# A change to a kernel

A Trainium2 kernel in Tile. Each change is traced through the code before it is run; then its result is given, and at the end why.

## The inputs

From the reference program:

~~~python
D_MODEL = 1024
BATCH = 1
SEQ = 256
DEPTH = 1
DN_HEADS = 8
DN_HEAD_DIM = 128
DN_WIDTH = DN_HEADS * DN_HEAD_DIM
DN_CONV = 5
CHUNK = 64
SC_WIDTH = D_MODEL
SC_CONV = 3
N_BRANCH = 2
IN_SIZES = (3 * DN_WIDTH, DN_WIDTH, 2 * DN_HEADS, 2 * DN_HEADS, 3 * SC_WIDTH, N_BRANCH * D_MODEL)
IN_WIDTH = sum(IN_SIZES)
N_EXPERTS = 32
TOP_K = 4
D_FF = D_MODEL
SWIGLU_LIMIT = 7.0
SWIGLU_ALPHA = 1.702
MOE_BLOCK = 256
EPS = 1e-6
kernel_name = "hybrid_gdn_shortconv_moe_adaln_encoder"
_drawn_inputs = setup_inputs
def setup_inputs(seed: int = 0) -> dict:
    key = jax.random.key(seed)
    ks = jax.random.split(key, 24)
    nrm = lambda k, shape, s: jax.random.normal(k, shape, jnp.float32) * s
    dt = jnp.exp(jax.random.uniform(ks[6], (DEPTH, 2, DN_HEADS), jnp.float32,
                                    math.log(1e-3), math.log(1e-1)))
    return {
        "x": nrm(ks[0], (BATCH, SEQ, D_MODEL), 1.0),
        "c": nrm(ks[1], (BATCH, D_MODEL), 1.0),
        "ada_w": nrm(ks[2], (DEPTH, D_MODEL, 6 * D_MODEL), 0.5 * D_MODEL ** -0.5),
        "ada_b": nrm(ks[3], (DEPTH, 6 * D_MODEL), 0.02),
        "norm1_w": 1.0 + nrm(ks[4], (DEPTH, D_MODEL), 0.02),
        "w_in": nrm(ks[5], (DEPTH, D_MODEL, IN_WIDTH), D_MODEL ** -0.5),
        "conv_qkv_w": nrm(ks[7], (DEPTH, DN_CONV, 3 * DN_WIDTH), DN_CONV ** -0.5),
        "a_log": jnp.log(jax.random.uniform(ks[8], (DEPTH, 2, DN_HEADS), jnp.float32, 1.0, 16.0)),
        "dt_bias": dt + jnp.log(-jnp.expm1(-dt)),
        "onorm_w": 1.0 + nrm(ks[9], (DEPTH, DN_HEAD_DIM), 0.02),
        "w_up_a": nrm(ks[10], (DEPTH, DN_WIDTH, D_MODEL), DN_WIDTH ** -0.5),
        "conv_sc_w": nrm(ks[11], (DEPTH, SC_CONV, SC_WIDTH), SC_CONV ** -0.5),
        "w_out_sc": nrm(ks[12], (DEPTH, SC_WIDTH, D_MODEL), SC_WIDTH ** -0.5),
        "w_o": nrm(ks[13], (DEPTH, D_MODEL, D_MODEL), D_MODEL ** -0.5),
        "norm2_w": 1.0 + nrm(ks[14], (DEPTH, D_MODEL), 0.02),
        "router_w": nrm(ks[15], (DEPTH, D_MODEL, N_EXPERTS), D_MODEL ** -0.5),
        "router_b": nrm(ks[16], (DEPTH, N_EXPERTS), 0.01),
        "moe_w1": nrm(ks[17], (DEPTH, N_EXPERTS, D_MODEL, 2 * D_FF), D_MODEL ** -0.5),
        "moe_b1": nrm(ks[18], (DEPTH, N_EXPERTS, 2 * D_FF), 0.01),
        "moe_w2": nrm(ks[19], (DEPTH, N_EXPERTS, D_FF, D_MODEL), D_FF ** -0.5),
        "moe_b2": nrm(ks[20], (DEPTH, N_EXPERTS, D_MODEL), 0.01),
        "final_norm_w": 1.0 + nrm(ks[21], (D_MODEL,), 0.02),
    }
def setup_inputs(seed=0):
    import zlib
    import numpy as np
    out = dict(_drawn_inputs(seed))
    spreads = {}
    factors = {'norm1_w': 4.619,
     'onorm_w': 63.264,
     'norm2_w': 80.808,
     'router_b': 156.96,
     'moe_b1': 200.0,
     'moe_b2': 200.0,
     'final_norm_w': 21.367}
    for name, (base, spread) in spreads.items():
        noise = np.random.default_rng([zlib.crc32(name.encode()), seed]).standard_normal(out[name].shape)
        drawn = base * np.exp(spread * noise) if base else spread * noise
        out[name] = __import__('jax').numpy.asarray(drawn.astype(out[name].dtype))
    for name, factor in factors.items():
        out[name] = (out[name] * factor).astype(out[name].dtype)
    return out
~~~

## The kernel

This version passes the check below. Parts that the changes do not touch are left out, as marked.

~~~python
from contextlib import ExitStack
import concourse.bass as bass
import concourse.tile as tile
from concourse import mybir
from concourse.bass import ds
from concourse._compat import with_exitstack
from concourse.masks import make_identity
FT = mybir.dt.float32
FR = mybir.dt.float32r
BF = mybir.dt.bfloat16
I32 = mybir.dt.int32
AF = mybir.ActivationFunctionType
# ... lines 13 to 43 left out
def encoder_block(ctx, tc, x, c, ada_w, ada_b, norm1_w, w_in, conv_qkv_w, a_log, dt_bias, onorm_w,
# ... lines 45 to 936 left out
    moe = ctx.enter_context(tc.tile_pool(name="moe", bufs=1))
# ... lines 938 to 942 left out
    h2h = moe.tile([128, 2, D], FR, name="h2h")
    h2l = moe.tile([128, 2, D], FR, name="h2l")
# ... lines 945 to 950 left out
    iota = moe.tile([128, 128], FT, name="iota")
    io = dict(channel_multiplier=0, allow_small_or_imprecise_dtypes=True)
    G.iota(iota, pattern=[[1, 128]], base=1, **io)
    capr = moe.tile([128, NE], FT, name="capr")
# ... lines 955 to 957 left out
    tri_s = moe.tile([128, 128], FT, name="tri_s")
    G.affine_select(out=tri_s, in_=one_f, pattern=[[1, 128]], compare_op=OP.is_gt, fill=0.0,
                    base=0, channel_multiplier=-1)
    ecol = moe.tile([128, 2], FT, name="ecol")
# ... lines 962 to 964 left out
    tgt = moe.tile([128, NQ, 4], FT, name="tgt")
# ... lines 966 to 968 left out
    erow = moe.tile([128, NE], FT, name="erow")
    G.iota(erow, pattern=[[1, NE]], base=0, **io)
    j32 = moe.tile([1, NE, 8], FT, name="j32")
    G.iota(j32, pattern=[[0, NE], [32, 8]], base=0, **io)
    b1c, gtf = rbox[3], rbox[4]
    b2c = moe.tile([128, 256], FT, name="b2c")
    fw = moe.tile([128, D], FT, name="fw")
    rks = moe.tile([128, 2, 2, NE], FT, name="rks")
    perm = moe.tile([128, NE], FT, name="perm")
    pidx_i = moe.tile([1, NE], I32, name="pidx_i")
    nov = moe.tile([1, NE + 1], I32, name="nov")
    sel4 = moe.tile([128, 2, 4, NE], FT, name="sel4")
    mr = moe.tile([128, 2, NE + 4], FT, name="mr")
    nmx = moe.tile([128, 2], FT, name="nmx")
    den = moe.tile([128, 2], FT, name="den")
    ex = moe.tile([128, 2, NE], FT, name="ex")
    gat = moe.tile([128, 2, 4, NE], FT, name="gat")
    rk = moe.tile([128, 2, NE], FT, name="rk")
    cnt = moe.tile([128, 1], FT, name="cnt")
    key = moe.tile([128, 3], FT, name="key")
    keyr = moe.tile([128, NE], FT, name="keyr")
    mx = [moe.tile([128, 8], FT, name=f"mx{t}") for t in range(2)]
# ... lines 991 to 1154 left out
                order.sort(key=lambda x: x[1])
            for ff, pa in order:
                f = f0 + ff
                for j in range(4):
                    i = PE.matmul(ys[pa][j * 32:(j + 1) * 32, 0:n], aT[:, pa, f, j * 32:(j + 1) * 32],
                                  w[own[4 * pa + j] // 2][:, own[4 * pa + j] % 2, ff, :], start=f == 0, stop=f == KT - 1,
                                  tile_position=(0, 32 * j), skip_group_check=True)
                    if nf > 2:
                        pin(i)
        ysb = []
        for pa in range(2):
            y = work.tile([128, 512], FT, name="ysb", tag="ysb", bufs=2)[:, 0:n]
            V.tensor_tensor(y, ys[pa][:, 0:n], gtf[:, c0:c0 + n], op=OP.mult)
            ysb.append(y)
        combine([gt[:, 0], gt[:, 1]], ysb, c0, n)
    def route_rest():
        for t in range(2):
            V.tensor_copy(sel4[:, t, 1:4], sel4[:, t, 0:1].to_broadcast([128, 3, NE]))
        p = misc()
        PE.matmul(p[:, 0:NE], one_f, sel4[:, 0, 1], start=True, stop=False, skip_group_check=True)
        PE.matmul(p[:, 0:NE], one_f, sel4[:, 1, 1], start=False, stop=True, skip_group_check=True)
        for t in range(2):
            PE.matmul(p[:, NE:NE + 1], sel4[:, t].rearrange("p b e -> p (b e)"), one_f[:, 0:1],
                      start=t == 0, stop=t == 1, skip_group_check=True)
        V.tensor_copy(cnt, p[:, NE:NE + 1])
        V.tensor_scalar(ecol[:, 1:2], ecol[:, 0:1], 4.0, None, op0=OP.is_ge)
        V.scalar_tensor_tensor(key[:, 0:1], cnt, 32.0, ecol[:, 0:1], op0=OP.mult, op1=OP.subtract)
        V.scalar_tensor_tensor(keyr, p[:, 0:NE], 32.0, erow, op0=OP.mult, op1=OP.subtract)
        V.tensor_scalar(keyr, keyr, key[:, 0:1], None, op0=OP.is_gt)
        V.tensor_reduce(key[:, 1:2], keyr[:, 4:NE], axis=mybir.AxisListType.X, op=OP.add)
        V.tensor_tensor(key[:, 1:2], key[:, 1:2], ecol[:, 1:2], op=OP.mult)
        V.tensor_scalar(key[:, 2:3], ecol[:, 0:1], 4.0, 0.0, op0=OP.subtract, op1=OP.min)
        V.tensor_tensor(key[:, 1:2], key[:, 1:2], key[:, 2:3], op=OP.add)
        V.tensor_scalar(perm, tgt.rearrange("p q m -> p (q m)"), key[:, 1:2], None, op0=OP.is_equal)
        for t in range(2):
            A.activation(ex[:, t], lg[:, t, 0:NE], AF.Exp, bias=nmx[:, t:t + 1])
            V.scalar_tensor_tensor(ex[:, t], ex[:, t], 1.0, sel[:, t], op0=OP.mult, op1=OP.mult,
                                   accum_out=den[:, t:t + 1])
        V.reciprocal(den, den)
        for t in range(2):
            V.tensor_scalar(gat[:, t], ex[:, t, None, :].to_broadcast([128, 4, NE]), den[:, t:t + 1], None, op0=OP.mult)
        p = misc()
        for t in range(2):
            PE.transpose(p[0:NE, t * 128:(t + 1) * 128], rk[:, t], ident)
            PE.transpose(p[:, (2 + t) * 128:(3 + t) * 128], gat[:, t].rearrange("p b e -> p (b e)"), ident)
        rT = work.tile([NE, 2, 128], FT, name="rT", tag="ysb", bufs=2)
        A.copy(rT, p[0:NE, 0:256].rearrange("p (t n) -> p t n", t=2))
        gT = work.tile([128, 2, 128], FT, name="gT", tag="ysb", bufs=2)
        A.copy(gT, p[:, 256:512].rearrange("p (t n) -> p t n", t=2))
        p = misc()
        for i, src in enumerate((rT, gT)):
            for t in range(2):
                PE.matmul(p[:, (2 * i + t) * NE:(2 * i + t + 1) * NE], src[0:NE, t], perm[0:NE], start=True, stop=True)
        V.tensor_copy(rks, p[:, 0:4 * NE].rearrange("p (i t e) -> p i t e", i=2, t=2))
        p = misc()
        PE.matmul(p[0:1, 0:NE], ecol[0:NE, 0:1], perm[0:NE], start=True, stop=True)
        PE.matmul(p[0:1, NE:2 * NE], cnt[0:NE], perm[0:NE], start=True, stop=True)
        V.tensor_copy(pidx_i, p[0:1, 0:NE])
        ex1 = moe.tile([1, NE], FT, name="ex1")
        V.tensor_tensor(ex1, p[0:1, NE:2 * NE], capr[0:1], op=OP.subtract)
        no = moe.tile([1, NE, 8], FT, name="no")
        V.tensor_tensor(no, ex1[:, :, None].to_broadcast([1, NE, 8]), j32, op=OP.is_gt)
        nof = moe.tile([1, NE + 1], FT, name="nof")
        V.tensor_reduce(nof[:, 0:NE], no, axis=mybir.AxisListType.X, op=OP.add)
        V.tensor_reduce(nof[:, NE:NE + 1], nof[:, 0:NE], axis=mybir.AxisListType.X, op=OP.add)
        V.tensor_copy(nov, nof)
        for b in range(4):
            bs = slice(32 * b, 32 * b + 32)
            V.tensor_tensor(b2c[bs], b2c[bs], gtf[bs, 256 * b:256 * b + 256], op=OP.mult)
        for t in range(2):
            for b in range(4):
                p = misc()
                PE.matmul(p[:, 0:256], gT[32 * b:32 * b + 32, t], b2c[32 * b:32 * b + 32], start=True, stop=True,
                          tile_position=(32 * b, 0), skip_group_check=True)
                xv = x1[:, t, b * 256:(b + 1) * 256]
                V.tensor_tensor(xv, xv, p[:, 0:256], op=OP.add)
    P0 = slots_of(0)
    xq = xq_tile()
    for k2 in range(1, 4):
        norm_cols(slice(256 * k2, 256 * k2 + 256))
# ... lines 1235 to 1241 stand in the diff
        xv = x1[:, t, c0:c0 + n]
        o = ssf[:, t, i:i + 1]
        junk = work.tile([128, 512], FT, name="junk", tag="th" if eng == "a" else "u", bufs=1)[:, 0:n]
        if eng == "a":
            A.activation(junk, xv, AF.Square, accum_out=o)
        else:
            V.scalar_tensor_tensor(junk, xv, 1.0, xv, op0=OP.mult, op1=OP.mult, accum_out=o)
    def finish_part(xf, i, engs="aa"):
        cs = slice(PARTS[i][0], PARTS[i][0] + PARTS[i][1])
        for t in range(2):
            square(t, i, engs[t])
        for t in range(2):
            V.tensor_tensor(xf[:, t, cs], x1[:, t, cs], fw[:, cs], op=OP.mult)
    for q in range(NQ):
        regs = None
        if q:
            _, regs = nc.values_load_multi_w_load_instructions(
                pidx_i[0:1, 4 * q:4 * q + 4], engines=[mybir.EngineType.SP], min_val=0, max_val=NE - 1)
        aT = work.tile([128, 2, KT, 128], FT, name="aT", tag="aT", bufs=1)
        box = []
        def mid0():
            if q:
                box.append(gates_of(q))
            if q == 1:
                for h in range(2):
                    row = work.tile([128, 512], FT, name="row", tag="u", bufs=1)[0:1]
                    nc.sync.dma_start(row, bass.AP(tensor=final_norm_w.tensor, offset=final_norm_w.offset + 512 * h,
                                                   ap=[[D, 1], [1, 512]]))
                    p = misc()
                    PE.matmul(p, one_f[0:1], row, start=True, stop=True)
                    A.copy(fw[:, 512 * h:512 * h + 512], p)
        def mid1():
            to_ff(gs, 0, aT)
            if q + 1 < NQ:
                box.append(slots_of(q + 1))
        gs = w1_half(q, 0, xq, bsel, regs, mid0)
        if q == 0:
            route_rest()
            box.append(gates_of(0))
        gs = w1_half(q, 1, xq, bsel, regs, mid1)
        if q + 1 < NQ:
            xq = gather(box[1])
            bsel = bias_rows(q + 1)
        else:
            xf = work.tile([128, KT, QS], FT, name="XT", tag="XT", bufs=1).rearrange("p (t a) b -> p t (a b)", t=2)
        to_ff(gs, 1, aT)
        for i, (c0, n) in enumerate(PARTS if q == NQ - 1 else ((0, 512), (512, 512))):
            w2_cols(q, c0, n, aT, box[0], regs)
            if q == NQ - 1 and i < len(PARTS) - 1:
                finish_part(xf, i)
    n_over = nc.values_load(nov[0:1, NE:NE + 1], min_val=0, max_val=8 * NE)
    with tc.If(n_over > 0), tc.tile_pool(name="over", bufs=1) as ov:
        V.tensor_tensor(rks[:, 0], rks[:, 0], capr[:, None, :].to_broadcast([128, 2, NE]), op=OP.subtract)
        with tc.For_i(0, NE, 1) as cp:
            pq = ov.tile([128, 2], FT, name="pq")
            V.tensor_copy(pq, rks[:, 0, :, ds(cp, 1)].rearrange("p t e -> p (t e)"))
            gq = ov.tile([128, 2], FT, name="gq")
            V.tensor_copy(gq, rks[:, 1, :, ds(cp, 1)].rearrange("p t e -> p (t e)"))
            ohe = ov.tile([128, 1], FT, name="ohe")
            V.tensor_copy(ohe, perm[:, ds(cp, 1)])
            e = nc.values_load(pidx_i[0:1, ds(cp, 1)], min_val=0, max_val=NE - 1)
            nb = nc.values_load(nov[0:1, ds(cp, 1)], min_val=0, max_val=8)
            with tc.For_i(0, nb, 1) as b:
                Po = ov.tile([128, 2, 32], FT, name="Po")
                Pg = ov.tile([128, 2, 32], FT, name="Pg")
                for t in range(2):
                    V.tensor_scalar(Po[:, t], iota[:, 0:32], pq[:, t:t + 1], None, op0=OP.is_equal)
                    V.tensor_scalar(Pg[:, t], iota[:, 0:32], pq[:, t:t + 1], gq[:, t:t + 1],
                                    op0=OP.is_equal, op1=OP.mult)
                V.tensor_scalar(pq, pq, -32.0, None, op0=OP.add)
                xo = ov.tile([128, KT, 32], FT, name="xo")
                p = misc()
                for k in range(KT):
                    n = 0
                    for t in range(2):
                        for hx in (h2h, h2l):
                            PE.matmul(p[:, k * 32:(k + 1) * 32], hx[:, t, k * 128:(k + 1) * 128].bitcast(FT),
                                      Po[:, t], start=n == 0, stop=n == 3, skip_group_check=True)
                            n += 1
                    A.activation(xo[:, k], p[:, k * 32:(k + 1) * 32], AF.Identity, scale=afc[:, k:k + 1],
                                 bias=mod[:, 24 + k:25 + k])
# ... lines 1323 to 1356 left out
        for i in range(len(PARTS) - 1):
            finish_part(xf, i)
    finish_part(xf, len(PARTS) - 1, "av")
    ss3 = moe.tile([128, 2], FT, name="ss3")
    rs3 = moe.tile([128, 2], FT, name="rs3")
    V.tensor_reduce(ss3, ssf, axis=mybir.AxisListType.X, op=OP.add)
# ... lines 1363 to 1394 left out
~~~

## The check

Each version is built for the chip and then run in the instruction-level simulator with its race detector on. The run must end, and the outputs must be finite and agree with the reference within bounds. A version can fail by a data race, a semaphore race, a deadlock, NaN or inf, wrong values, a read of memory that it has not written, or a refusal by the build. The simulator fills memory that was never written with NaN and refuses most reads of bytes that still belong to an earlier tile. Tile gives a tile its slot at its first write; tiles of one tag take their slots in the order in which the code first writes them, while other ready work may be reordered; a deadlock over slots is found when the kernel is built. The race detector takes semaphore waits and drains, with what follows from them, as order. Queue order serves between TensorE's matmuls and transposes, except in the row-tile case below; on another engine it does not order a compute instruction's write after an earlier compute instruction's read, whatever the distance. It also counts as data races, when nothing orders them, two engines on one PSUM bank and 32-partition quadrant, reads included; two matmuls from different row tiles of one tiling mode into one bank and quadrant; and two Pool instructions in which different Q7 cores both read or both write the same 16 partitions, the cores being counted from each operand's start partition. A wait on an engine's compute instruction covers its earlier compute instructions. Most reads of SBUF or PSUM bytes last written under another tensor's name are refused, padding included.

## Change 1, to the kernel above

~~~diff
--- before.py
+++ after.py
@@ -1235,7 +1235,7 @@
     for k in range(2):
         gather_part(P0, xq, (k,))
     bsel = bias_rows(0)
-    PARTS = ((0, 512), (512, 256), (768, 128), (896, 128))
+    PARTS = ((0, 512), (512, 256), (768, 256))
     ssf = moe.tile([128, 2, 4], FT, name="ssf")
     def square(t, i, eng="a"):
         c0, n = PARTS[i]
~~~

### Trace

1. The diff has one hunk. `PARTS` goes from four entries, `((0, 512), (512, 256), (768, 128), (896, 128))`, to three, `((0, 512), (512, 256), (768, 256))`. It touches the widths given to `w2_cols` at `q == NQ - 1`, the column slices in `finish_part`, the index `i` into `ssf`, and the trip counts using `len(PARTS)`. The next line, `ssf = moe.tile([128, 2, 4], FT, name="ssf")`, keeps its shape.

2. Coverage of columns: 0..511, 512..767, 768..1023. The sum is 512 + 256 + 256 = 1024 = D, so no column is dropped or done twice.

3. Which columns of `ssf` are written? `square` sets `o = ssf[:, t, i:i + 1]` and both branches write it through `accum_out=o`. The loop at `q == NQ - 1` calls `finish_part(xf, i)` under `i < len(PARTS) - 1`. With length 3, i = 0 and i = 1 pass and i = 2 does not. After the overflow block, `finish_part(xf, len(PARTS) - 1, "av")` runs i = 2. For t = 0 and t = 1 the written columns are therefore 0, 1 and 2. Before the change the indices were 0, 1, 2 and 3.

4. Who reads `ssf`? `V.tensor_reduce(ss3, ssf, axis=mybir.AxisListType.X, op=OP.add)` takes the whole tile, [128, 2, 4], and reduces the innermost four into [128, 2]. For t = 0 it reads words 0..3 of the row and for t = 1 words 4..7. Words 3 and 7 are column 3 of each t.

5. Does anything else write column 3? The tile is created on the printed line directly after `PARTS`, and between that line and `square` nothing fills it. The printed range from there through the `with tc.If` header and up to line 1322 has no memset of `ssf`. Lines 1323 to 1356 are left out; they lie inside the overflow block, where the following `for i in range(len(PARTS) - 1): finish_part(xf, i)` redoes columns 0 and 1. Their content is unseen, but that block is conditional on `n_over > 0`, and before the change all four columns had their `accum_out` writers, so a fill there would have had no purpose. Nothing printed closes the suspicion: words 3 and 7 of each partition have no writer under the name `ssf`.

6. What does the read meet? `moe` has bufs=1 and `ssf` is a name of its own, so its slot is 32 bytes of data, padded. If those bytes were never used, they hold NaN from the simulator's fill; if they belonged to an earlier tile, the read under a new name is refused. Either way the access at `tensor_reduce` is to memory not written under this tile. Could the NaN be what is reported first? The check names a read of unwritten memory as a failure in itself, and the reduce is that read; a NaN in `ss3` would only be its consequence.

7. The remaining place is the width of the last part. `w2_cols(q, 768, 256, aT, box[0], regs)` has n = 256, the width already used by entry (512, 256). `ys[pa][j * 32:(j + 1) * 32, 0:n]` is 256 fp32, 1 KiB, inside a 2 KiB bank. `y = ...[:, 0:n]` ends at 256 and `gtf[:, c0:c0 + n]` ends at 1024. The setup of `w2_cols`, with its weight loads and the meaning of `nf`, is left out; it receives a width it has already received once.

8. `junk` is cut from [128, 512] with `[:, 0:n]`, n = 256, so it fits both tags "th" and "u". `finish_part` with "av" puts t = 0 on ScalarE and t = 1 on VectorE, as earlier, over twice the columns. In `V.tensor_tensor(xf[:, t, cs], x1[:, t, cs], fw[:, cs], op=OP.mult)` the slice 768:1024 stays within `xf`, [128, 2, 1024], and `fw`, [128, 1024]. All three operands keep the same shape.

9. Weighing: the column arithmetic and tile widths hold. The mismatch is between three parts and a four-column `ssf` that is reduced whole. It is met on every schedule, because no ordering creates the missing writer. The forecast is a failure at the reduce into `ss3`, as a read of memory never written or still another tile's; NaN in the norm would be the alternative label for the same fault.

Verdict before the run: it reads memory that it has not written, or goes out of bounds (chance of passing: 4 in 100).

### Result

The version read memory that it had not written, or went out of bounds.

~~~text
RuntimeError: Attempt to read data for sbuf tensor ssf_5068 (id: 551) accessed memory that's potentially conflicting with
  - dx_4816 (line 244, id: 500)
~~~

## Trying a fix

Steps 4 to 6 found this fault. The message's `ssf_5068` is the tile read whole by `V.tensor_reduce(ss3, ssf, ...)`, and `dx_4816` is the earlier tile whose bytes still lie under the unwritten column 3. The repair gives `ssf` one column per part, so that the reduce reads only written words.

~~~diff
--- before.py
+++ after.py
@@ -1237,5 +1237,5 @@
     bsel = bias_rows(0)
     PARTS = ((0, 512), (512, 256), (768, 256))
-    ssf = moe.tile([128, 2, 4], FT, name="ssf")
+    ssf = moe.tile([128, 2, len(PARTS)], FT, name="ssf")
     def square(t, i, eng="a"):
         c0, n = PARTS[i]
~~~

With three columns, `finish_part` writes indices 0, 1 and 2 for both t, and the reduce reads exactly those six words. The tile shrinks from 32 to 24 bytes per partition, so space cannot grow. The remaining risk lies in left-out lines: a use of `ssf` with a fixed count of four, or a dependence of the last 256-wide part on narrower widths, in `w2_cols` or in the final store. Neither looks likely. Chance of passing: 88 in 100.

The patched version passed the check.

The run confirms that three columns in `ssf` satisfy the check, with the three-part `PARTS` kept; the patched version was not run on a chip. The patch cures the fault, since each word that the reduce reads now has a writer, and it gives up nothing of the change. The forecast guessed at left-out lines, that none needs four columns or a narrower last part; the run bears this out.

## Why change 1 failed

The deciding rule comes from the check: most reads of SBUF or PSUM bytes last written under another tensor's name are refused, as this one was. The message does not name the reading instruction; the reduce into `ss3` is the likely one, since it is the printed read of the whole tile. In the earlier kernel four parts wrote all four columns.

On a chip (not run) the harm would be real: the code adds whatever words 3 and 7 hold into the sum of squares that goes to `ss3`, so leftover data would corrupt it.

The trace in hindsight. The cause was reached; steps 3 to 5 decide it and hold. Step 6 left open whether the bytes were never used or belonged to an earlier tile; the message settles it as an earlier tile. Step 5 rested partly on left-out lines, arguing that a fill there would have had no purpose; the refusal bears out that column 3 had no writer. Step 7's doubt about the width of the last part is settled by the patched version, which keeps the same three parts and passes.

To carry over. When a list that drives per-part accumulator writes is shortened, compare its new length with the shape of the tile holding the partial sums and with the extent of the reduction that reads them.
